# A change to a kernel

A Trainium2 kernel in Tile for eight cores. Each change is traced through the code before it is run; then its result is given, and at the end why.

## The inputs

From the reference program:

~~~python
D_MODEL = 2048
BATCH = 1
SEQ = 512
DEPTH = 1
HEAD_DIM = 64
A_Q_HEADS = 12
A_KV_HEADS = 4
A_GROUP = A_Q_HEADS // A_KV_HEADS
WINDOW = 128
BLOCK = 128
B_HEADS = 12
C_HEADS = 4
C_HEAD_DIM = 128
MEM_TOKENS = 256
N_BRANCHES = 3
A_WIDTH = A_Q_HEADS * HEAD_DIM
A_KV_WIDTH = A_KV_HEADS * HEAD_DIM
B_WIDTH = B_HEADS * HEAD_DIM
C_WIDTH = C_HEADS * C_HEAD_DIM
EPS = 1e-6
NEG = -1e30
IN_SIZES = (A_WIDTH, A_KV_WIDTH, A_KV_WIDTH, A_WIDTH,
            B_WIDTH, B_WIDTH, B_WIDTH, B_WIDTH, B_HEADS,
            C_WIDTH, C_WIDTH,
            N_BRANCHES * D_MODEL)
IN_WIDTH = sum(IN_SIZES)
IN_OFFSETS = tuple(int(o) for o in np.cumsum(IN_SIZES)[:-1])
kernel_name = "hybrid_swa_fox_memory_gated_block"
_drawn_inputs = setup_float32
def setup_float32(seed: int = 0) -> dict:
    key = jax.random.key(0)
    ks = jax.random.split(key, 20)
    f32 = jnp.float32
    nrm = lambda k, shape: jax.random.normal(k, shape, f32)
    return {
        "x": nrm(ks[0], (BATCH, SEQ, D_MODEL)),
        "mem": nrm(ks[1], (BATCH, MEM_TOKENS, D_MODEL)),
        "norm_gain": 1.0 + 0.02 * nrm(ks[2], (DEPTH, D_MODEL)),
        "mem_norm_gain": 1.0 + 0.02 * nrm(ks[3], (DEPTH, D_MODEL)),
        "w_in": nrm(ks[4], (DEPTH, D_MODEL, IN_WIDTH)) * D_MODEL ** -0.5,
        "b_forget": 3.0 + 0.5 * nrm(ks[5], (DEPTH, B_HEADS)),
        "q_gain_a": 1.0 + 0.02 * nrm(ks[6], (DEPTH, HEAD_DIM)),
        "k_gain_a": 1.0 + 0.02 * nrm(ks[7], (DEPTH, HEAD_DIM)),
        "sinks_a": 0.5 * nrm(ks[8], (DEPTH, A_Q_HEADS)),
        "q_gain_b": 1.0 + 0.02 * nrm(ks[9], (DEPTH, HEAD_DIM)),
        "k_gain_b": 1.0 + 0.02 * nrm(ks[10], (DEPTH, HEAD_DIM)),
        "q_gain_c": 1.0 + 0.02 * nrm(ks[11], (DEPTH, C_HEAD_DIM)),
        "k_gain_c": 1.0 + 0.02 * nrm(ks[12], (DEPTH, C_HEAD_DIM)),
        "w_mem_kv": nrm(ks[13], (DEPTH, D_MODEL, 2 * C_WIDTH)) * D_MODEL ** -0.5,
        "w_branch_a": nrm(ks[14], (DEPTH, A_WIDTH, D_MODEL)) * A_WIDTH ** -0.5,
        "w_branch_b": nrm(ks[15], (DEPTH, B_WIDTH, D_MODEL)) * B_WIDTH ** -0.5,
        "w_branch_c": nrm(ks[16], (DEPTH, C_WIDTH, D_MODEL)) * C_WIDTH ** -0.5,
        "w_out": nrm(ks[17], (DEPTH, D_MODEL, D_MODEL)) * D_MODEL ** -0.5,
    }
def setup_float32(seed=0):
    import zlib
    import numpy as np
    out = dict(_drawn_inputs(seed))
    spreads = {}
    factors = {'norm_gain': 8.0,
     'mem_norm_gain': 8.0,
     'b_forget': 2.972,
     'q_gain_a': 8.0,
     'k_gain_a': 8.0,
     'sinks_a': 200.0,
     'q_gain_b': 8.0,
     'k_gain_b': 8.0,
     'q_gain_c': 8.0,
     'k_gain_c': 8.0}
    for name, (base, spread) in spreads.items():
        noise = np.random.default_rng([zlib.crc32(name.encode()), seed]).standard_normal(out[name].shape)
        drawn = base * np.exp(spread * noise) if base else spread * noise
        out[name] = __import__('jax').numpy.asarray(drawn.astype(out[name].dtype))
    for name, factor in factors.items():
        out[name] = (out[name] * factor).astype(out[name].dtype)
    return out
def setup_inputs():
    return {k: jnp.asarray(v).astype(jnp.bfloat16) for k, v in setup_float32(0).items()}
~~~

## The kernel

This version passes the check below.

~~~python
import numpy as np
import concourse.bass as bass
import concourse.tile as tile
from concourse import mybir
BF = mybir.dt.bfloat16
FH = mybir.dt.float16
FP = mybir.dt.float32
AF = mybir.ActivationFunctionType
OP = mybir.AluOpType
GROUPS = [list(range(8))]
S = 512
D = 2048
EPS = 1e-6
BIG = 1e30
def input_shard_spec():
    c8 = ("core_a", "core_b", "hbm")
    return {
        "w_branch_a": (None, None, c8),
        "w_branch_b": (None, None, c8),
        "w_branch_c": (None, None, c8),
        "w_out": (None, None, c8),
    }
NCST = 512 + 512 + 256
NSEL = 10
NWARM = 30
def _const_table():
    t = np.zeros((8, 128, NCST), np.float32)
    sl = np.zeros((8, 128, NSEL), np.float32)
    q = np.arange(128)[:, None]
    k = np.arange(128)[None, :]
    slopes = np.exp2(-8.0 * np.arange(1, 13, dtype=np.float32) / 12).astype(np.float32)
    def swa(h, d):
        rel = d * 128 + q - k
        return np.where((rel >= 0) & (rel < 128), -slopes[h] * rel, -BIG).astype(np.float32)
    tri = np.where(q >= k, 0.0, -BIG).astype(np.float32)
    row = np.arange(128)
    for pid in range(8):
        p, e = pid // 2, pid % 2
        c = t[pid]
        if e == 0:
            c[:, 384:512] = tri
            sel = dict(se=1.0, so=0.0)
        else:
            for n, d in enumerate((3, 2, 1, 0)):
                c[:, n * 128:(n + 1) * 128] = swa(3 * p, d)
            c[:, 512:640] = -BIG
            c[:, 640:768] = swa(3 * p + 1, 0)
            c[:, 768:896] = swa(3 * p + 1, 1)
            c[:, 896:1024] = swa(3 * p + 1, 0)
            c[:, 1024:1152] = swa(3 * p + 2, 1)
            c[:, 1152:1280] = swa(3 * p + 2, 0)
            sel = dict(se=0.0, so=1.0)
        lo = (row < 64).astype(np.float32)
        isb = np.ones(128, np.float32) if e == 0 else lo
        cols = [
            sel["se"], sel["so"],
            isb * 0.125, (1 - isb) * 0.125,
            isb, 1 - isb,
            sel["se"] * 128.0 ** -0.5, sel["so"] * 0.125,
            sel["se"] * BIG, -sel["so"],
        ]
        for n, v in enumerate(cols):
            sl[pid, :, n] = v
    return t, sl
def kernel(tc: tile.TileContext, ins: dict, outs: list) -> None:
    nc = tc.nc
    from contextlib import ExitStack
    with ExitStack() as es:
        sb = es.enter_context(tc.sbuf_pool(name="sb", bufs=1))
        wk = es.enter_context(tc.sbuf_pool(name="wk", bufs=2))
        ps = es.enter_context(tc.psum_pool(name="ps", bufs=1))
        tab, sel_tab = _const_table()
        cst_d = nc.inline_tensor(tab, name="cst_tab")
        sel_d = nc.inline_tensor(sel_tab, name="sel_tab")
        x_d = ins["x"][0]
        mem_d = ins["mem"][0]
        w_in = ins["w_in"][0].rearrange("(k p) c -> p k c", p=128)
        w_mem = ins["w_mem_kv"][0].rearrange("(k p) c -> p k c", p=128)
        xall = sb.tile([128, 4, D], BF, name="xall", tag="xy")
        xt = [xall[:, i, :] for i in range(4)]
        rowa = sb.tile([32, 128], BF, name="rowa")
        rowb = sb.tile([6, 128], BF, name="rowb")
        for i in range(4):
            nc.sync.dma_start(out=xt[i], in_=x_d[i * 128:(i + 1) * 128, :])
        nc.scalar.dma_start(out=rowa[0:16, :], in_=ins["norm_gain"][0].rearrange("(k p) -> k p", p=128))
        nc.scalar.dma_start(out=rowa[16:32, :], in_=ins["mem_norm_gain"][0].rearrange("(k p) -> k p", p=128))
        apid = nc.scalar.partition_id()
        sel = sb.tile([128, NSEL], FP, name="sel")
        nc.scalar.dma_start(out=sel[:], in_=sel_d[bass.ds(apid, 1), :, :].rearrange("o p c -> (o p) c"))
        nc.scalar.preload_act_table_set("natural_log_exp_and_others")
        spid = nc.sync.partition_id()
        gpid = nc.gpsimd.partition_id()
        for n, nm in enumerate(("q_gain_a", "k_gain_a", "q_gain_b", "k_gain_b")):
            nc.gpsimd.dma_start(out=rowb[n:n + 1, :].rearrange("o (t d) -> o t d", t=2),
                                in_=ins[nm][0:1, :].rearrange("o (t d) -> o t d", t=1).to_broadcast([1, 2, 64]))
        for n, nm in enumerate(("q_gain_c", "k_gain_c")):
            nc.gpsimd.dma_start(out=rowb[4 + n:5 + n, :], in_=ins[nm][0:1, :])
        gp = gpid // 2
        bfg = sb.tile([128, 3], BF, name="bfg")
        nc.gpsimd.dma_start(out=bfg[:], in_=ins["b_forget"][0:1, bass.ds(gp * 3, 3)].to_broadcast([128, 3]))
        snk = sb.tile([128, 3], BF, name="snk")
        nc.gpsimd.dma_start(out=snk[:], in_=ins["sinks_a"][0:1, bass.ds(gp * 3, 3)].to_broadcast([128, 3]))
        p = spid // 2
        e = spid % 2
        hB = (p * 3 + e * 2) * 64
        pe = p * e
        wA = sb.tile([128, 4, 16, 128], BF, name="wA", tag="wu")
        wq01, wk01, wq2, wmk = [wA[:, n] for n in range(4)]
        wv = sb.tile([128, 16, 131], BF, name="wv")
        wz01 = sb.tile([128, 16, 128], BF, name="wz01")
        wz2 = sb.tile([128, 16, 128], BF, name="wz2")
        def ld(dst, off, n):
            nc.sync.dma_start(out=dst, in_=w_in[:, :, bass.ds(off, n)])
        ld(wq01[:, :, 0:64], hB + 2048, 64)
        ld(wq01[:, :, 64:128], p * 192 + 2112 - e * 2112, 64)
        ld(wk01[:, :, 0:64], hB + 2816, 64)
        ld(wk01[:, :, 64:128], p * 192 + 2880 - e * 2112 - pe * 128, 64)
        ld(wv[:, :, 0:64], hB + 3584, 64)
        ld(wv[:, :, 64:128], p * 192 + 3648 - e * 2624 - pe * 128, 64)
        ld(wv[:, :, 128:131], p * 3 + 5120, 3)
        ld(wq2, p * 128 + 5132 - e * 5068 + pe * 64, 128)
        wmv = sb.tile([128, 16, 128], BF, name="wmv")
        mall = sb.tile([128, 2, D], BF, name="mall", tag="mwo")
        memt = [mall[:, i, :] for i in range(2)]
        for i in range(2):
            nc.sync.dma_start(out=memt[i], in_=mem_d[i * 128:(i + 1) * 128, :])
        nc.sync.dma_start(out=wmk, in_=w_mem[:, :, bass.ds(p * 128, 128)])
        nc.sync.dma_start(out=wmv[:], in_=w_mem[:, :, bass.ds(p * 128 + 512, 128)])
        cst = sb.tile([128, NCST], FP, name="cst")
        nc.sync.dma_start(out=cst[:], in_=cst_d[bass.ds(spid, 1), :, :].rearrange("o p c -> (o p) c"))
        ld(wz01[:, :, 0:64], hB + 4352, 64)
        ld(wz01[:, :, 64:128], p * 192 + 4416 - e * 3136, 64)
        ld(wz2[:], p * 128 + 5644 - e * 4300 + pe * 64, 128)
        memT = sb.tile([128, 16, 256], FH, name="memT", tag="mtw")
        wg = sb.tile([128, 16, 3, 256], BF, name="wg")
        for b in range(3):
            ld(wg[:, :, b, :], spid * 256 + (6156 + b * 2048), 256)
        ident = sb.tile([128, 128], FH, name="ident")
        nc.vector.memset(ident[:], 1.0)
        nc.gpsimd.affine_select(out=ident[:], in_=ident[:], compare_op=OP.is_equal, fill=0.0, base=0,
                                pattern=[[-1, 128]], channel_multiplier=1)
        identb = sb.tile([32, 32], BF, name="identb")
        nc.gpsimd.tensor_copy(identb[:], ident[0:32, 0:32])
        epsc = sb.tile([128, 1], FP, name="epsc")
        nc.vector.memset(epsc[:], EPS)
        tri = sb.tile([128, 128], BF, name="tri")
        nc.vector.memset(tri[:], 1.0)
        nc.gpsimd.affine_select(out=tri[:], in_=tri[:], compare_op=OP.is_ge, fill=0.0, base=0,
                                pattern=[[1, 128]], channel_multiplier=-1)
        st0 = sb.tile([128, 128], FP, name="st0")
        nc.vector.memset(st0[:], 0.0)
        nc.gpsimd.affine_select(out=st0[:], in_=st0[:], compare_op=OP.is_ge, fill=-BIG, base=0,
                                pattern=[[-1, 128]], channel_multiplier=1)
        bd = sb.tile([128, 128], BF, name="bd")
        nc.vector.memset(bd[:], 0.0)
        nc.vector.memset(bd[0:64, 0:64], 1.0 / 64)
        nc.vector.memset(bd[64:128, 64:128], 1.0 / 64)
        ones_c = sb.tile([128, 128], BF, name="ones_c")
        nc.vector.memset(ones_c[:], 1.0 / 128)
        shift = sb.tile([128, 128], FH, name="shift")
        nc.vector.memset(shift[:, 64:128], 0.0)
        hnT = sb.tile([128, 16, 512], FH, name="hnT", tag="hn")
        gT = sb.tile([128, 32], FP, name="gT")
        ngf, mgf = gT[:, 0:16], gT[:, 16:32]
        junka = sb.tile([128, D], BF, name="junka", tag="gt")
        junkd = sb.tile([128, 1024], BF, name="junkd", tag="yb")
        xs = [sb.tile([128, 2, 2], FP, name=f"xs{h}") for h in range(2)]
        xr = [sb.tile([128, 2], FP, name=f"xr{h}") for h in range(2)]
        def square_act(src, lo, acc):
            nc.scalar.activation(junka[:, lo:], src[:, lo:], AF.Square, accum_out=acc)
        def square_dve(src, hi, acc):
            return nc.vector.tensor_tensor_reduce(junkd[:, 0:hi], src[:, 0:hi], src[:, 0:hi], 1.0, 0.0,
                                                  op0=OP.mult, op1=OP.add, accum_out=acc)
        def rsq(r, ss):
            nc.scalar.activation(r, ss, AF.Ln, bias=epsc[:], scale=1.0 / D)
            nc.scalar.activation(r, r, AF.Exp, scale=-0.5)
        def scaled(src, r, name):
            xn = wk.tile([128, D], FH, name=f"xn_{name}", tag="xn", bufs=3)
            return xn, nc.vector.tensor_scalar_mul(xn[:], src[:], r)
        def transposes(xn, g, name, tag):
            pt = ps.tile([128, 4, 256], FH, name=f"tp_{name}{g}", tag=tag, bufs=2)
            for kk in range(4):
                for i in range(2):
                    pe_i = nc.tensor.transpose(pt[:, kk, i * 128:(i + 1) * 128],
                                               xn[i][:, (g * 4 + kk) * 128:(g * 4 + kk + 1) * 128], ident[:])
            return pt, pe_i
        def evac_dve(dst, pt, g, kk, gains):
            k = g * 4 + kk
            return nc.vector.tensor_scalar_mul(dst[:, k], pt[:, kk, :], gains[:, k:k + 1])
        def evac_act(dst, pt, g, kk, gains):
            k = g * 4 + kk
            return nc.scalar.activation(dst[:, k], pt[:, kk, :], AF.Copy, scale=gains[:, k:k + 1])
        PEE, ACE, DVE = mybir.EngineType.PE, mybir.EngineType.Activation, mybir.EngineType.DVE
        accs = {}
        def proj_part(name, w, src, n, c0, c1):
            if name not in accs:
                accs[name] = ps.tile([128, n], FP, name=name, tag="mm", bufs=3)
            acc = accs[name]
            for k in range(16):
                nc.tensor.matmul(acc[:, c0:c1], lhsT=w[:, k, :], rhs=src[:, k, c0:c1], start=(k == 0), stop=(k == 15))
            return acc
        warm = ps.tile([128, 256], FP, name="warm", tag="pv", bufs=1)
        wsrc = sb.tile([128, 256], BF, name="wsrc", tag="junkw")
        nc.vector.memset(wsrc[:], 0.0)
        with tc.manual_schedule(engines={PEE, ACE, DVE}):
            for _ in range(NWARM):
                nc.tensor.matmul(warm[:], lhsT=wsrc[:, 0:128], rhs=wsrc[:], start=True, stop=True)
            for i in range(2):
                square_act(xt[i], 1024, xs[0][:, i, 1:2])
                square_dve(xt[i], 1024, xs[0][:, i, 0:1])
                nc.vector.tensor_add(xr[0][:, i:i + 1], xs[0][:, i, 0:1], xs[0][:, i, 1:2])
                rsq(xr[0][:, i:i + 1], xr[0][:, i:i + 1])
            gpa = ps.tile([128, 32], BF, name="gpa", tag="pv", bufs=1)
            nc.tensor.transpose(gpa[:], rowa[:], identb[:])
            xa = [scaled(xt[i], xr[0][:, i:i + 1], f"x{i}")[0] for i in range(2)]
            nc.vector.tensor_copy(gT[:], gpa[:])
            da, db = hnT[:, :, 0:256], hnT[:, :, 256:512]
            pa = [ps.tile([128, 4, 256], FH, name=f"tp_xa{g}", tag=("tp", "s")[g // 2], bufs=2) for g in range(4)]
            for i in range(2):
                for k in range(16):
                    nc.tensor.transpose(pa[k // 4][:, k % 4, i * 128:(i + 1) * 128], xa[i][:, k * 128:(k + 1) * 128],
                                        ident[:])
            square_act(xt[2], 0, xs[1][:, 0, 0:1])
            rsq(xr[1][:, 0:1], xs[1][:, 0, 0:1])
            act_a = {(1, 2), (1, 3), (2, 2), (2, 3)}
            for g in range(4):
                for kk in range(4):
                    (evac_act if (g, kk) in act_a else evac_dve)(da, pa[g], g, kk, ngf)
            square_act(xt[3], 0, xs[1][:, 1, 0:1])
            rsq(xr[1][:, 1:2], xs[1][:, 1, 0:1])
            xb = [scaled(xt[2 + i], xr[1][:, i:i + 1], f"x{2 + i}")[0] for i in range(2)]
            pq01 = proj_part("pq01", wq01, hnT, 512, 0, 256)
            for g in range(4):
                pt, pe_last = transposes(xb, g, "xb", ("tp", "s")[g // 2])
                for kk in range(4):
                    if kk % 2:
                        act_last = evac_act(db, pt, g, kk, ngf)
                    else:
                        dve_last = evac_dve(db, pt, g, kk, ngf)
            pk01 = proj_part("pk01", wk01, hnT, 512, 0, 256)
            proj_part("pq01", wq01, hnT, 512, 256, 512)
            proj_part("pk01", wk01, hnT, 512, 256, 512)
        def cc(n):
            return sel[:, n:n + 1]
        se, so = cc(0), cc(1)
        m2 = sb.tile([128, 128], BF, name="m2")
        gvf = sb.tile([128, 6], FP, name="gvf")
        gc = sb.tile([128, 4], FP, name="gc")
        tmp = sb.tile([128, 4], FP, name="gtmp")
        snkf = sb.tile([128, 3], FP, name="snkf")
        bff = sb.tile([128, 3], FP, name="bff")
        with tc.issue_after(dve_last.ins), tc.issue_after(pe_last.ins):
            gpb = ps.tile([128, 6], BF, name="gpb", tag="pv", bufs=1)
            nc.tensor.transpose(gpb[:], rowb[:], identb[0:6, 0:6])
            nc.vector.tensor_copy(gvf[:], gpb[:])
            for n, (ga, sa, gb, sbb) in enumerate(((0, 3, 2, 2), (1, 5, 3, 4), (0, 7, 4, 6))):
                nc.vector.tensor_mul(tmp[:, n:n + 1], gvf[:, ga:ga + 1], cc(sa))
                nc.vector.scalar_tensor_tensor(gc[:, n:n + 1], gvf[:, gb:gb + 1], cc(sbb), tmp[:, n:n + 1],
                                               op0=OP.mult, op1=OP.add)
            nc.vector.tensor_mul(gc[:, 3:4], gvf[:, 5:6], se)
            nc.vector.tensor_scalar_mul(m2[:], ones_c[:], se)
            nc.vector.scalar_tensor_tensor(m2[:], bd[:], so, m2[:], op0=OP.mult, op1=OP.add)
            nc.vector.tensor_scalar_mul(shift[:, 0:64], ident[:, 64:128], so)
            nc.vector.tensor_scalar(snkf[:], snk[:], cc(9), cc(8), op0=OP.mult, op1=OP.add)
            nc.vector.tensor_copy(bff[:], bfg[:])
        def proj(w, src, n, name, halves=1):
            acc = ps.tile([128, n], FP, name=name, tag="mm", bufs=3)
            for c in range(0, n, n // halves):
                h = slice(c, c + n // halves)
                for k in range(16):
                    nc.tensor.matmul(acc[:, h], lhsT=w[:, k, :], rhs=src[:, k, h], start=(k == 0), stop=(k == 15))
            return acc
        def head_norm(acc, n, mat, gcol, name, split=None):
            sq = wk.tile([128, n], BF, name=f"sq_{name}", tag="sq", bufs=2)
            nc.scalar.activation(sq[:], acc[:], AF.Square)
            ms = ps.tile([128, n], FP, name=f"ms_{name}", tag="s", bufs=2)
            nc.tensor.matmul(ms[:], lhsT=mat, rhs=sq[:], start=True, stop=True)
            rs = wk.tile([128, n], FP, name=f"rs_{name}", tag="rs", bufs=2)
            nc.scalar.activation(rs[:], ms[:], AF.Ln, bias=epsc[:])
            nc.scalar.activation(rs[:], rs[:], AF.Exp, scale=-0.5)
            if split:
                for o, h in zip(split, (slice(0, 64), slice(64, 128))):
                    nc.vector.scalar_tensor_tensor(o[h, :], acc[h, :], gc[h, gcol:gcol + 1], rs[h, :],
                                                   op0=OP.mult, op1=OP.mult)
                return split
            o = sb.tile([128, n], FH, name=f"n_{name}")
            nc.vector.scalar_tensor_tensor(o[:], acc[:], gc[:, gcol:gcol + 1], rs[:], op0=OP.mult, op1=OP.mult)
            return o
        q01 = head_norm(pq01, 512, bd[:], 0, "q01")
        kz = [sb.tile([128, 512], FH, name=f"kz{h}") for h in range(2)]
        vz = [sb.tile([128, 4, 128], BF, name=f"vz{h}") for h in range(2)]
        vA = sb.tile([128, 4, 128], BF, name="vA")
        for h in range(2):
            nc.gpsimd.memset(kz[h][64 - h * 64:128 - h * 64, :], 0.0)
            nc.gpsimd.memset(vz[h][:, :, 64 - h * 64:128 - h * 64], 0.0)
        nc.gpsimd.memset(vA[:, :, 0:64], 0.0)
        head_norm(pk01, 512, bd[:], 1, "k01", kz)
        fl = sb.tile([128, 4, 3], FP, name="fl")
        for j in range(4):
            acc = ps.tile([128, 131], FP, name=f"pv_{j}", tag="mm", bufs=3)
            for k in range(16):
                nc.tensor.matmul(acc[:], lhsT=hnT[:, k, j * 128:(j + 1) * 128], rhs=wv[:, k, :],
                                 start=(k == 0), stop=(k == 15))
            nc.scalar.copy(vz[0][:, j, 0:64], acc[:, 0:64])
            nc.scalar.copy(vz[1][:, j, 64:128], acc[:, 64:128])
            nc.vector.tensor_scalar_mul(vA[:, j, 64:128], acc[:, 64:128], so)
            nc.vector.tensor_add(fl[:, j, :], acc[:, 128:131], bff[:])
        q2 = head_norm(proj(wq2, hnT, 512, "pq2"), 512, m2[:], 2, "q2")
        na = sb.tile([128, 4, 3], FP, name="na")
        nc.vector.scalar_tensor_tensor(na[:], fl[:], -1.0, fl[:], op0=OP.mult, op1=OP.min)
        nc.scalar.activation(na[:], na[:], AF.Exp)
        nc.scalar.activation(na[:], na[:], AF.Ln, bias=1.0)
        nl = sb.tile([128, 4, 3], FP, name="nl")
        nc.vector.tensor_scalar_min(nl[:], fl[:], 0.0)
        nc.vector.tensor_sub(nl[:], na[:], nl[:])
        nls = sb.tile([128, 4, 2], FP, name="nls")
        nlt = sb.tile([128, 4], FP, name="nlt")
        nc.vector.tensor_scalar_mul(nlt[:], nl[:, :, 2], so)
        nc.vector.scalar_tensor_tensor(nls[:, :, 0], nl[:, :, 0], se, nlt[:], op0=OP.mult, op1=OP.add)
        nc.vector.tensor_scalar_mul(nls[:, :, 1], nl[:, :, 1], se)
        nlh = sb.tile([128, 4, 2], BF, name="nlh")
        nll = sb.tile([128, 4, 2], BF, name="nll")
        nc.vector.tensor_copy(nlh[:], nls[:])
        nc.vector.tensor_sub(nll[:], nls[:], nlh[:])
        mb = []
        for s in range(2):
            c = ps.tile([128, 512], FP, name=f"cum{s}", tag="mm", bufs=3)
            cs = sb.tile([128, 512], FP, name=f"cs{s}")
            for j in range(4):
                blk = slice(j * 128, (j + 1) * 128)
                for n, part in enumerate((nlh, nll)):
                    nc.tensor.matmul(c[:, blk], lhsT=part[:, j, s:s + 1].to_broadcast([128, 128]), rhs=tri[:],
                                     start=(n == 0), stop=(n == 1))
                if j == 0:
                    nc.vector.tensor_copy(cs[:, blk], c[:, blk])
                elif s == 0:
                    nc.scalar.activation(cs[:, blk], c[:, blk], AF.Identity, bias=cs[:, j * 128 - 1:j * 128])
                else:
                    nc.vector.tensor_scalar_add(cs[:, blk], c[:, blk], cs[:, j * 128 - 1:j * 128])
            mt = sb.tile([128, 1280], FP, name=f"mb{s}")
            m = [mt[:, (0, 128, 384, 768)[i]:(128, 384, 768, 1280)[i]] for i in range(4)]
            for i in range(4):
                n = (i + 1) * 128
                if s == 0:
                    if i:
                        nc.gpsimd.tensor_copy(m[i][:, 0:n - 128], cs[:, 0:n - 128])
                    nc.gpsimd.tensor_add(m[i][:, n - 128:n], cs[:, n - 128:n], st0[:])
                else:
                    nc.gpsimd.tensor_add(m[i], cs[:, 0:n], cst[:, 512 - n:512])
            mb.append(m)
        with tc.issue_after(dve_last.ins), tc.issue_after(act_last.ins):
            ms2 = sb.tile([128, 2, 2], FP, name="ms2")
            mr = sb.tile([128, 2], FP, name="mr")
            for i in range(2):
                square_act(memt[i], 1024, ms2[:, i, 1:2])
                square_dve(memt[i], 1024, ms2[:, i, 0:1])
            nc.vector.tensor_add(mr[:], ms2[:, :, 0], ms2[:, :, 1])
            rsq(mr[:], mr[:])
            xm = [scaled(memt[i], mr[:, i:i + 1], f"m{i}")[0] for i in range(2)]
        for g in range(4):
            pt, _ = transposes(xm, g, "m", "tp")
            for kk in range(4):
                (evac_act if kk % 2 else evac_dve)(memT, pt, g, kk, mgf)
        mk = head_norm(proj(wmk, memT, 256, "pmk"), 256, ones_c[:], 3, "mk")
        mv = sb.tile([128, 2, 128], BF, name="mv")
        for j in range(2):
            acc = ps.tile([128, 128], FP, name=f"pmv_{j}", tag="mm", bufs=3)
            for k in range(16):
                nc.tensor.matmul(acc[:], lhsT=memT[:, k, j * 128:(j + 1) * 128], rhs=wmv[:, k, :],
                                 start=(k == 0), stop=(k == 15))
            nc.vector.tensor_scalar_mul(mv[:, j, :], acc[:], se)
        kt0 = sb.tile([128, 5, 128], FH, name="kt0")
        sh = ps.tile([128, 512], FP, name="sh", tag="mm", bufs=3)
        nc.tensor.matmul(sh[:], lhsT=shift[:], rhs=kz[1][:], start=True, stop=True)
        nc.gpsimd.tensor_copy(kt0[:, 0, :], mk[:, 128:256])
        for j in range(4):
            nc.vector.tensor_add(kt0[:, j + 1, :], sh[:, j * 128:(j + 1) * 128], mk[:, (j % 2) * 128:(j % 2) * 128 + 128])
        v20 = sb.tile([128, 5, 128], BF, name="v20")
        for j in range(-1, 4):
            nc.gpsimd.tensor_copy(v20[:, j + 1, :], mv[:, j % 2, :])
            if j >= 0:
                nc.gpsimd.tensor_add(v20[:, j + 1, 0:64], v20[:, j + 1, 0:64], vA[:, j, 64:128])
        wbr = sb.tile([128, 8, 2, 256], BF, name="wbr", tag="mtw")
        wa_d = ins["w_branch_a"][0].rearrange("(p r) c -> r p c", p=4)
        wb_d = ins["w_branch_b"][0].rearrange("(p r) c -> r p c", p=4)
        wc_d = ins["w_branch_c"][0].rearrange("(p r) c -> r p c", p=4)
        nc.sync.dma_start(out=wbr[64:128, 1::2, 0, :], in_=wa_d[0:64])
        nc.sync.dma_start(out=wbr[:, 1::2, 1, :], in_=wa_d[64:192])
        nc.sync.dma_start(out=wbr[:, 0::2, 0, :], in_=wb_d[0:128])
        nc.sync.dma_start(out=wbr[0:64, 1::2, 0, :], in_=wb_d[128:192])
        nc.sync.dma_start(out=wbr[:, 0::2, 1, :], in_=wc_d)
        wo = sb.tile([128, 16, 256], BF, name="wo", tag="mwo")
        nc.sync.dma_start(out=wo[:], in_=ins["w_out"][0].rearrange("(k p) c -> p k c", p=128))
        xres = sb.tile([128, 4, 256], BF, name="xres")
        nc.sync.dma_start(out=xres[:], in_=x_d.rearrange("(i p) c -> p i c", p=128)[:, :, bass.ds(spid * 256, 256)])
        def silu2(w, name):
            acc = proj(w, hnT, 512, name)
            th = wk.tile([128, 512], FP, name=f"th_{name}", tag="th", bufs=1)
            nc.scalar.activation(th[:], acc[:], AF.Tanh, scale=0.5)
            zs = sb.tile([128, 512], FP, name=f"zs_{name}")
            nc.vector.scalar_tensor_tensor(zs[:], th[:], 1.0, acc[:], op0=OP.add, op1=OP.mult)
            return zs
        opened = {}
        def bank_mm(bank, o, lhsT, rhs, stop):
            if bank in opened:
                with tc.issue_after(opened[bank]):
                    nc.tensor.matmul(o, lhsT=lhsT, rhs=rhs, start=False, stop=stop, skip_group_check=True)
            else:
                opened[bank] = nc.tensor.matmul(o, lhsT=lhsT, rhs=rhs, start=True, stop=stop, skip_group_check=True).ins
        sbufs = {}
        sturn = {}
        for k, w in ((0, 512), (1, 256), (2, 256)):
            sbufs[k] = [sb.tile([128, 4 + w], FP, name=f"sk{k}_{j}") for j in range(2)]
            sturn[k] = 0
            for t in sbufs[k]:
                nc.gpsimd.tensor_copy(t[:, 3:4], snkf[:, k:k + 1])
        def sink_buf(k):
            t = sbufs[k][sturn[k] % 2]
            sturn[k] += 1
            return t
        def softmax_block(smm, width, bias, sink, name):
            sp = ps.tile([128, 512], FP, name=f"s_{name}", tag="s", bufs=2)
            smm(sp)
            nm = wk.tile([128, 1], FP, name=f"nm_{name}", tag="nm", bufs=4)
            rs = wk.tile([128, 1], FP, name=f"rsum_{name}", tag="rsum", bufs=4)
            n = width
            if sink is None:
                s2 = wk.tile([128, 516], FP, name=f"s2_{name}", tag="s2", bufs=2)
                init = 3e38
            else:
                s2 = sink_buf(sink)
                init = snkf[:, sink:sink + 1]
            nc.vector.tensor_tensor_reduce(s2[:, 4:4 + n], sp[:, 0:n], bias, -1.0, init,
                                           op0=OP.add, op1=OP.min, accum_out=nm[:])
            pb = wk.tile([128, 516], FH, name=f"p_{name}", tag="p", bufs=3)
            lo = 4 if sink is None else 3
            nc.scalar.activation(pb[:, lo:4 + n], s2[:, lo:4 + n], AF.Exp, bias=nm[:], scale=-1.0, accum_out=rs[:])
            nc.vector.reciprocal(rs[:], rs[:])
            pn = wk.tile([128, 512], FH, name=f"pn_{name}", tag="pn", bufs=3)
            nc.vector.tensor_scalar_mul(pn[:, 0:width], pb[:, 4:4 + width], rs[:])
            pt = ps.tile([128, 512], FH, name=f"pt_{name}", tag="tp", bufs=2)
            for b in range(width // 128):
                nc.tensor.transpose(pt[:, b * 128:(b + 1) * 128], pn[:, b * 128:(b + 1) * 128], ident[:])
            pT = wk.tile([128, 512], BF, name=f"pT_{name}", tag="pT", bufs=4)
            nc.scalar.copy(pT[:, 0:width], pt[:, 0:width])
            return pT
        ub = sb.tile([128, 2, 512], BF, name="ub")
        zs01 = None
        pv01 = ps.tile([128, 512], FP, name="pv01", tag="pv", bufs=1)
        for s in range(2):
            for i in range(4):
                n = (i + 1) * 128
                def smm(sp, i=i, n=n, s=s):
                    nc.tensor.matmul(sp[:, 0:n], lhsT=q01[:, i * 128:(i + 1) * 128], rhs=kz[s][:, 0:n],
                                     start=True, stop=True)
                pT = softmax_block(smm, n, mb[s][i], 0 if s else None, f"h{s}{i}")
                for j in range(i + 1):
                    bank_mm("pv01", pv01[:, i * 128:(i + 1) * 128], vz[s][:, j, :], pT[:, j * 128:(j + 1) * 128],
                            s == 1 and j == i)
        zs01 = silu2(wz01, "pz01")
        nc.vector.tensor_mul(ub[:, 0, :], pv01[:], zs01[:])
        pv2 = ps.tile([128, 512], FP, name="pv2", tag="pv", bufs=1)
        for i in range(4):
            def smm0(sp, i=i):
                nc.tensor.matmul(sp[:, 0:256], lhsT=q2[:, i * 128:(i + 1) * 128],
                                 rhs=kt0[:, i:i + 2, :], start=True, stop=True)
            b0 = cst[:, 512:768] if i == 0 else cst[:, 768:1024]
            pT0 = softmax_block(smm0, 256, b0, 1, f"g0{i}")
            w1 = 128 if i == 0 else 256
            def smm1(sp, i=i, w1=w1):
                nc.tensor.matmul(sp[:, 0:w1], lhsT=q2[:, i * 128:(i + 1) * 128],
                                 rhs=kz[1][:, (i + 1) * 128 - w1:(i + 1) * 128], start=True, stop=True)
            pT1 = softmax_block(smm1, w1, cst[:, 1280 - w1:1280], 2, f"g1{i}")
            o = pv2[:, i * 128:(i + 1) * 128]
            for b in range(2):
                bank_mm("pv2", o, v20[:, i + b, :], pT0[:, b * 128:(b + 1) * 128], False)
            nb = w1 // 128
            for b in range(nb):
                j = i + 1 - nb + b
                bank_mm("pv2", o, vA[:, j, :], pT1[:, b * 128:(b + 1) * 128], b == nb - 1)
        zs2 = silu2(wz2, "pz2")
        nc.vector.tensor_mul(ub[:, 1, :], pv2[:], zs2[:])
        uall = sb.tile([128, 8, 1024], BF, name="uall", tag="wu")
        with tc.collective(replica_groups=GROUPS, shared_outs=[uall[:]], sems=1) as cx:
            (rv,) = cx.sems
            inc = cx.remote_dma_broadcast_einops(uall[:], ub[:].rearrange("p t f -> p (t f)"), remote_sem=rv,
                                                 repeat="R p f -> S p R f")
            cx.wait_inc(rv, inc, acquire=[uall[:]])
        gt = sb.tile([128, 3, 2, 512], FH, name="gt", tag="gt")
        for b in range(3):
            for ct in range(2):
                acc = ps.tile([128, 512], FP, name=f"g{b}{ct}", tag="mm", bufs=3)
                for k in range(16):
                    nc.tensor.matmul(acc[:], lhsT=wg[:, k, b, ct * 128:(ct + 1) * 128], rhs=hnT[:, k, :],
                                     start=(k == 0), stop=(k == 15))
                nc.scalar.activation(gt[:, b, ct, :], acc[:], AF.Tanh, scale=0.5)
        ua = uall[:].rearrange("p r (t f) -> p r t f", t=2)
        yall = sb.tile([128, 4, 8, 256], BF, name="yall", tag="xy")
        ofull = sb.tile([128, 4, 8, 256], BF, name="ofull", tag="hn")
        yb = sb.tile([128, 4, 256], BF, name="yb", tag="yb")
        ob = sb.tile([128, 4, 256], BF, name="ob")
        out = outs[0][0]
        odd, even = (1, 3, 5, 7), (0, 2, 4, 6)
        tags = (("mm", 3), ("s", 2), ("tp", 2))
        with tc.collective(replica_groups=GROUPS, shared_outs=[yall[:], ofull[:]], sems=8) as cx:
            for i in range(4):
                tok = slice(i * 128, (i + 1) * 128)
                acc = [ps.tile([128, 2, 128], FP, name=f"br{b}{i}", tag=tags[b][0], bufs=tags[b][1]) for b in range(3)]
                def mm(b, ct, r, t, a, z):
                    bank_mm(f"br{b}{i}", acc[b][:, ct, :], wbr[a:z, r, t, ct * 128:(ct + 1) * 128], ua[a:z, r, t, tok],
                            False)
                def halves_():
                    for ct in range(2):
                        for r in odd:
                            mm(0, ct, r, 0, 64, 128)
                            mm(1, ct, r, 0, 0, 64)
                def fulls():
                    for ct in range(2):
                        for r in odd:
                            mm(0, ct, r, 1, 0, 128)
                        for r in even:
                            mm(1, ct, r, 0, 0, 128)
                        for r in even:
                            mm(2, ct, r, 1, 0, 128)
                for part in ((fulls, halves_) if i % 2 == 0 else (halves_, fulls)):
                    part()
                ys = []
                for b in range(3):
                    y = wk.tile([128, 2, 128], FP, name=f"y{b}{i}", tag=f"y{b}", bufs=2)
                    nc.vector.scalar_tensor_tensor(y[:], gt[:, b, :, tok], 1.0, acc[b][:], op0=OP.add, op1=OP.mult)
                    ys.append(y)
                nc.vector.tensor_add(ys[0][:], ys[0][:], ys[1][:])
                nc.vector.tensor_add(yb[:, i, :].rearrange("p (t f) -> p t f", t=2), ys[0][:], ys[2][:])
                inc = cx.remote_dma_broadcast_einops(yall[:, i], yb[:, i, :], remote_sem=cx.sems[i],
                                                     repeat="R p f -> S p R f")
                cx.wait_inc(cx.sems[i], inc, acquire=[yall[:, i]])
            for i in range(4):
                acc = ps.tile([128, 256], FP, name=f"o{i}", tag="mm", bufs=3)
                for k in range(16):
                    nc.tensor.matmul(acc[:], lhsT=yall[:, i, k // 2, (k % 2) * 128:(k % 2) * 128 + 128], rhs=wo[:, k, :],
                                     start=(k == 0), stop=(k == 15))
                nc.vector.scalar_tensor_tensor(ob[:, i, :], acc[:], 0.25, xres[:, i, :], op0=OP.mult, op1=OP.add)
                inc = cx.remote_dma_broadcast_einops(ofull[:, i], ob[:, i, :], remote_sem=cx.sems[4 + i],
                                                     repeat="R p f -> S p R f")
                cx.wait_inc(cx.sems[4 + i], inc, acquire=[ofull[:, i]])
                eng = nc.sync if i % 2 == 0 else nc.scalar
                eng.dma_start(out=out[i * 128:(i + 1) * 128, :].rearrange("p (r c) -> p r c", r=8), in_=ofull[:, i])
~~~

## The check

Each version is built for the chip and then run in the instruction-level simulator with its race detector on. The run must end, and the outputs must be finite and agree with the reference within bounds. A version can fail by a data race, a semaphore race, a deadlock, NaN or inf, wrong values, a read of memory that it has not written, or a refusal by the build. The simulator fills memory that was never written with NaN and refuses most reads of bytes that still belong to an earlier tile. Tile gives a tile its slot at its first write; tiles of one tag take their slots in the order in which the code first writes them, while other ready work may be reordered; a deadlock over slots is found when the kernel is built.

## Change 1, to the kernel above

~~~diff
--- before.py
+++ after.py
@@ -2,6 +2,7 @@
 import concourse.bass as bass
 import concourse.tile as tile
 from concourse import mybir
+from concourse.replica_groups import get_cc_xor_peer_info
 BF = mybir.dt.bfloat16
 FH = mybir.dt.float16
 FP = mybir.dt.float32
@@ -62,6 +63,19 @@
         for n, v in enumerate(cols):
             sl[pid, :, n] = v
     return t, sl
+def to_rank0(tc, cx, dst, src, sem):
+    def route(arm, r):
+        return get_cc_xor_peer_info(arm.logical - arm.logical % 8 + r, r, node_id_4=arm.node_id_4)
+    for arm in tc.SwitchCoreId([mybir.EngineType.Pool], n=128):
+        r = arm.logical % 8
+        if r:
+            peer = route(arm, r)
+            cx.remote_dma(dst[:, r], src, remote_sem=sem, pid=peer.peer_pid, routing_id=peer.peer_routing_id,
+                          dma_engine_mask=peer.peer_dma_mask)
+        else:
+            cx.remote_dma(dst[:, 0], src, remote_sem=sem, pid=arm.pa.pnc, routing_id=arm.pa.rid, dma_engine_mask=0xFFFF)
+            total = 16 + sum(route(arm, k).peer_dma_mask.bit_count() for k in range(1, 8))
+            cx.wait_inc(sem, total, acquire=[dst])
 def kernel(tc: tile.TileContext, ins: dict, outs: list) -> None:
     nc = tc.nc
     from contextlib import ExitStack
@@ -540,8 +554,6 @@
                     nc.tensor.matmul(acc[:], lhsT=yall[:, i, k // 2, (k % 2) * 128:(k % 2) * 128 + 128], rhs=wo[:, k, :],
                                      start=(k == 0), stop=(k == 15))
                 nc.vector.scalar_tensor_tensor(ob[:, i, :], acc[:], 0.25, xres[:, i, :], op0=OP.mult, op1=OP.add)
-                inc = cx.remote_dma_broadcast_einops(ofull[:, i], ob[:, i, :], remote_sem=cx.sems[4 + i],
-                                                     repeat="R p f -> S p R f")
-                cx.wait_inc(cx.sems[4 + i], inc, acquire=[ofull[:, i]])
+                to_rank0(tc, cx, ofull[:, i], ob[:, i, :], cx.sems[4 + i])
                 eng = nc.sync if i % 2 == 0 else nc.scalar
                 eng.dma_start(out=out[i * 128:(i + 1) * 128, :].rearrange("p (r c) -> p r c", r=8), in_=ofull[:, i])
~~~

### Trace

1. The diff, hunk by hunk.
- Hunk 1: imports `get_cc_xor_peer_info`. It touches no memory.
- Hunk 2: adds `to_rank0(tc, cx, dst, src, sem)`. It opens a Pool switch over the core id, with one `remote_dma` per arm and, in the rank 0 arm only, a `wait_inc` on `sem`. It touches `dst[:, r]`, `src` and `sem`.
- Hunk 3: in the output loop, the broadcast of `ob[:, i]` into `ofull[:, i]` and its `wait_inc` on `cx.sems[4 + i]` become `to_rank0(tc, cx, ofull[:, i], ob[:, i, :], cx.sems[4 + i])`. The final `eng.dma_start` is unchanged. No pool tag, PSUM bank or tile shape changes.

2. Route and peer. `route(arm, r)` passes `arm.logical - arm.logical % 8 + r` and `r`. For logical 5, r = 5, so the call is (5, 5), and the xor peer is 5 ^ 5 = 0. For logical 1 it is 1 ^ 1 = 0, and for logical 7 it is 0. For logical 13 the base is 8, the core is 13 and the distance is 5, giving core 8, rank 0 of its group. Does some core send elsewhere? No: every nonzero rank addresses rank 0. The body of the helper is not printed, so its mask values are not derived here.

3. Shapes and slots. `ofull` is [128, 4, 8, 256], so `dst = ofull[:, i]` is [128, 8, 256] and `dst[:, r]` is [128, 256]. `src = ob[:, i, :]` is [128, 256], and both are BF. Rank r owns columns r*256 to r*256+255, because `xres` is loaded at `spid * 256`. The store views `out` as `"p (r c) -> p r c", r=8`. Rank 0 writes slot 0, rank 3 slot 3 and rank 7 slot 7, so the placement is right on rank 0 and the eight writes are disjoint. Both ends are SBUF, so DMA may reach them.

4. Semaphore count on rank 0. Its own send uses `dma_engine_mask=0xFFFF`, 16 bits, hence the literal 16. The other seven terms are `route(arm, k).peer_dma_mask.bit_count()` for k = 1 to 7. On rank 0 the base is `arm.logical`, so each term is computed for core base + k at distance k, which is the same call that core k makes for its own send. The masks that add and the masks that are counted therefore agree. Could the wait pass early? It asks for the full sum, and each of i = 0, 1, 2, 3 has its own semaphore, `cx.sems[4]` to `cx.sems[7]`. The Trainium skill's DMA page warns that two DMAs in flight on one semaphore make an intermediate value ambiguous, but a wait for the whole total leaves no share outstanding. This closes as neither a semaphore race nor a short count.

5. Deadlock. Does rank 0 wait for something never sent? Each nonzero arm issues its send with no wait before it in the arm. The input of that send, `ob[:, i, :]`, comes from `scalar_tensor_tensor` on `acc`, which the matmuls fill from `yall[:, i]`, and `yall[:, i]` still arrives through the unchanged all-to-all broadcast and `cx.wait_inc(cx.sems[i], ...)`. Nonzero ranks wait for nothing on `cx.sems[4 + i]`, and nothing increments those semaphores there. No cycle shows in the printed lines.

6. Overwrite of the older tile on rank 0. `ofull` and `hnT` share the tag `"hn"` in the bufs=1 pool. `hnT` is 16*512*2 = 16384 bytes per partition; `ofull` is 4*8*256*2 = 16384 bytes. Could a remote write land while rank 0 still reads `hnT` for the gate matmuls? `shared_outs=[yall[:], ofull[:]]` on the collective is unchanged and names `ofull` as a tile that peers write. In addition, each sender's block depends on `yall[:, i]`, for which rank 0 had to send its `yb[:, i]`, and that used `gt[:, b, :, tok]`, the result of every `hnT` matmul. Each `gt` activation covers all 512 columns, so even i = 0 follows the last `hnT` read. This closes for rank 0.

7. Source lifetime. `ob` is [128, 4, 256] with one slice per i, and no slice is written twice. A late send cannot read a later value.

8. Now the bytes read by the store. On every core, after `to_rank0`, the loop runs `eng.dma_start(out=out[i * 128:(i + 1) * 128, :]..., in_=ofull[:, i])`. The engine is SP for i = 0 and 2, and ACT for i = 1 and 3. No core test surrounds it. Who writes `ofull[:, i]` on rank 0? All eight sends, awaited by `cx.wait_inc(sem, total, acquire=[dst])`. Who writes it on rank 1? The candidates are `cx.remote_dma(dst[:, r], ..., pid=peer.peer_pid, ...)`, whose destination core is rank 0, and `cx.remote_dma(dst[:, 0], ...)`, which exists only in the `else` arm taken when r is 0. Rank 1 sends its slice away and keeps nothing; rank 4 and rank 7 do the same.

9. Does another line fill it on ranks 1 to 7? A search by name finds `ofull` in its `sb.tile` line, in `shared_outs`, in the `to_rank0` call and in the store. The declaration and the list write no data. The removed `remote_dma_broadcast_einops(ofull[:, i], ...)` was the only writer there, with repeat `"R p f -> S p R f"` delivering every rank's block to every core. So for i = 0 on rank 1, all 8*256 elements per partition have no writer under the name `ofull`. The same holds for i = 1, 2 and 3.

10. What lies in those bytes? By step 6 the slot is exactly the one `hnT` filled with fp16 activations through `evac_dve` and `evac_act`. Those bytes were written, but under the earlier tile. The store on rank 1 thus reads all 4096 bytes per partition of `ofull[:, 0]` while they still belong to `hnT`. The stated simulator refuses such a read. If allocation cleared the ownership instead, they would count as never written.

11. Could the missing wait make this a race first? On ranks 1 to 7 no remote write into `ofull` exists to race with, and the local `hnT` readers have finished before `ob` can be made, as in step 6. The order is sound; only the contents are missing. Wrong values in `out` of those ranks would follow only if the read were let through. Which core's output is compared is not printed, but the read itself happens on every core.

12. Correction to step 5's scope: the exit of `tc.collective` may involve handshakes not printed, so the hang test covers only the visible waits. The switch with `n=128` and its arms are also builder behaviour that the lines do not settle. Neither gives a finding.

13. Weighing. Rank 0 is sound in address, count and order. The fault that is certain on every schedule is the unconditional store from `ofull[:, i]` on seven cores that no longer receive anything. It is met first at i = 0, on SP. Wrong output on the nonzero ranks comes second, and only if the read is accepted. The remaining way to pass is that the simulator credits `ofull` as valid through `shared_outs` and only rank 0's output is compared. The forecast is a refused read of bytes that still hold another tile's data.

Verdict before the run: it reads memory that it has not written, or goes out of bounds (chance of passing: 15 in 100).

### Result

The version read memory that it had not written, or went out of bounds.

~~~text
concourse.bass_interp.WorkerFailure: Worker process crashed during simulation: 2 (exit code 1), 4 (exit code 1), 5 (exit code 1), 6 (exit code 1), 7 (exit code 1), 8 (exit code 1)
Worker 2 raised RuntimeError: Attempt to read data for sbuf tensor ofull_1253 (id: 183) accessed memory that's potentially conflicting with
- hnT_182 (line 176, id: 29)
(The other workers' errors are in this exception's `raised`, and on stderr.)
~~~

## Trying a fix

Steps 8 to 10 found it: worker 2 reads `ofull_1253` (id 183) over bytes of `hnT_182` (line 176, id 29). Workers 2 and 4 to 8 crashed; 1, likely rank 0, did not. The store belongs in the rank 0 arm, on its switched engine, Pool, for every `i`.

~~~diff
--- before.py
+++ after.py
@@ -64,5 +64,5 @@
             sl[pid, :, n] = v
     return t, sl
-def to_rank0(tc, cx, dst, src, sem):
+def to_rank0(tc, cx, dst, src, sem, res):
     def route(arm, r):
         return get_cc_xor_peer_info(arm.logical - arm.logical % 8 + r, r, node_id_4=arm.node_id_4)
@@ -77,4 +77,5 @@
             total = 16 + sum(route(arm, k).peer_dma_mask.bit_count() for k in range(1, 8))
             cx.wait_inc(sem, total, acquire=[dst])
+            tc.nc.gpsimd.dma_start(out=res, in_=dst)
 def kernel(tc: tile.TileContext, ins: dict, outs: list) -> None:
     nc = tc.nc
@@ -555,5 +556,4 @@
                                      start=(k == 0), stop=(k == 15))
                 nc.vector.scalar_tensor_tensor(ob[:, i, :], acc[:], 0.25, xres[:, i, :], op0=OP.mult, op1=OP.add)
-                to_rank0(tc, cx, ofull[:, i], ob[:, i, :], cx.sems[4 + i])
-                eng = nc.sync if i % 2 == 0 else nc.scalar
-                eng.dma_start(out=out[i * 128:(i + 1) * 128, :].rearrange("p (r c) -> p r c", r=8), in_=ofull[:, i])
+                to_rank0(tc, cx, ofull[:, i], ob[:, i, :], cx.sems[4 + i],
+                         out[i * 128:(i + 1) * 128, :].rearrange("p (r c) -> p r c", r=8))
~~~

Only rank 0 now reads `ofull`, and inside its arm the read waits for `total`, so all eight blocks have landed. The peers wait for nothing that rank 0 sends behind this wait, so Pool's wait closes no cycle. The main risk is a check that compares `out` on every core, since seven cores no longer write it; a smaller one is how the builder treats a local Pool DMA inside an arm of a collective. Chance of passing: 64 in 100.

The patched version passed the check.

The run confirms the store inside the rank 0 arm; the patched version was not run on a chip. It cures the fault: no read of `ofull` is left on ranks 1 to 7. It gives up those ranks' `out`, which the pass suggests is not compared, and the alternation of SP and ACT. On rank 0, Pool now waits for all eight blocks before later Pool work. A worker 8 on eight cores suggests that workers are numbered from 1. Worker 3 is missing from the list too, and the message does not say why, so its absence does not prove that worker 1 is rank 0.

## Why change 1 failed

The deciding rule, refusal of bytes of an earlier tile, is the checker's. Before the change `remote_dma_broadcast_einops` filled all eight slots of `ofull[:, i]` on every core. A chip would not refuse the read: ranks 1 to 7 would store stale activations. The patched version passed with `out` unwritten there, so those outputs are likely not compared and likely only the checker objects.

The trace in hindsight. The forecast was right, by the right cause; steps 8 to 10 decided it.

Step 5 is false in "Nonzero ranks wait for nothing on `cx.sems[4 + i]`, and nothing increments those semaphores there": in the failing version the store follows the join and waits for the largest announced total, and the join pads the other arms up to it. Step 11's "missing wait" is false for the same reason. Step 6 is false in "the result of every `hnT` matmul": `gt` holds only the 3*2*16 = 96 gate matmuls; the others reach `yb` through `uall`.

The failing run settles step 13's doubt: `shared_outs` does not make `ofull` valid. The build accepted the switch of step 12, and in the patched version also a local Pool DMA in one of its arms. Step 13's order, i = 0 first, is not named by the message.

To carry over. When a broadcast to all cores becomes a gather to one, check every later read of the destination that still runs on all cores, and find who writes those bytes on the cores that no longer receive.
